# The end-of-kernel semaphore clear no longer waits for the scalar-queue store; `late` gets its own wait and decrement

A Trainium2 kernel in Tile, reviewed for correctness before it was run.

## The reference

~~~python
import numpy as np
def setup_inputs():
    batch, seq, dim = 32, 512, 1024
    return {
        "x": np.random.randn(batch, seq, dim).astype(np.float32),
    }
def reference(x: np.ndarray) -> np.ndarray:
    return np.sum(x, axis=-1).astype(np.float32)
import numpy as _np_drawn
_drawn = setup_inputs
def setup_inputs():
    _np_drawn.random.seed(54002051)
    return _drawn()
~~~

## The kernel before

This version passed the check below.

~~~python
import concourse.bass as bass
import concourse.tile as tile
from concourse import bass_utils, mybir
F32 = mybir.dt.float32
ADD = mybir.AluOpType.add
COPY = mybir.ActivationFunctionType.Copy
X = mybir.AxisListType.X
BLOCKS = (32, 48, 48)
LEAD = 1
G = 16
BUFS = 3
ACT_ROWS = 7
CUT = 544
CUTS = (0, 9, 13, 15)
SPLIT = 96
EARLY = 2
def row_sums(nc, x: bass.AP, out: bass.AP):
    P = nc.NUM_PARTITIONS
    x_flat = x.flatten_outer_dims()
    R, D = x_flat.shape
    C = R // P
    assert R % P == 0 and C == sum(BLOCKS) and all(n % G == 0 for n in BLOCKS)
    out_flat = out.rearrange("a (b c) -> (a b c)", c=1)
    def block(r0, n):
        x_b = x_flat[r0 : r0 + P * n].rearrange("(p c) d -> p (c d)", p=P)
        out_b = out_flat[r0 : r0 + P * n].rearrange("(p c) -> p c", p=P)
        return x_b, out_b
    def sbuf(name, n):
        return nc.alloc_sbuf_tensor(name, [P, n], F32)
    n_groups = C // G
    groups, stores = [], []
    r0 = 0
    for k, n in enumerate(BLOCKS):
        x_b, out_b = block(r0, n)
        res = sbuf(f"res{k}", n)
        for c in range(0, n, G):
            groups.append((x_b, res, c))
        stores.append((out_b, res, n))
        r0 += P * n
    x_z, res_z, c_z = groups[-1]
    xt = [sbuf(f"xt{i}", G * D) for i in range(BUFS)]
    tail = sbuf("tail", D + 16)
    pairs = [sbuf(f"pairs{i}", D // 2) for i in range(3)]
    names = [f"slot{i}" for i in range(BUFS)] + ["first", "piece0", "piece1", "piece2", "tail0"]
    names += ["tail1", "vec", "act", "early0", "early1", "early2", "late", "store"]
    sems = {n: nc.alloc_semaphore(n) for n in names}
    slots = [sems[f"slot{i}"] for i in range(BUFS)]
    vec, act = sems["vec"], sems["act"]
    numbers = [s.num for s in sems.values()]
    assert numbers == list(range(numbers[0], numbers[0] + len(numbers)))
    count = {"vec": 0, "act": 0}
    def rows_dve(t, j, n, res, c):
        nc.vector.tensor_reduce(
            out=res[:, c : c + n],
            in_=t[:, j * D : (j + n) * D].rearrange("p (j d) -> p j d", d=D),
            axis=X,
            op=ADD,
        ).then_inc(vec, 1)
        count["vec"] += 1
    def rows_act(t, j, n, res, c):
        for i in range(n):
            v = t[:, (j + i) * D : (j + i + 1) * D]
            nc.scalar.activation(
                out=v, in_=v, func=COPY, accum_out=res[:, c + i : c + i + 1]
            ).then_inc(act, 1)
            count["act"] += 1
    def pairs_dve(t, a, b, acc, pairs):
        h = (a + b) // 2
        nc.vector.tensor_tensor_reduce(
            out=pairs[:, 0 : h - a], in0=t[:, a:h], in1=t[:, h:b], scale=1.0, scalar=0.0,
            op0=ADD, op1=ADD, accum_out=acc,
        ).then_inc(vec, 1)
        count["vec"] += 1
    last = xt[(n_groups - 1) % BUFS]
    x_0 = groups[0][0]
    loads = [(0, xt[0][:, 0:D], x_0[:, 0:D], sems["first"])]
    loads.append((0, xt[0][:, D : G * D], x_0[:, D : G * D], slots[0]))
    full = {0: 16}
    for b in range(1, n_groups - 1):
        x_b, _, c = groups[b]
        loads.append((b, xt[b % BUFS][:, :], x_b[:, c * D : (c + G) * D], slots[b % BUFS]))
        full[b] = (full[b - BUFS] if b >= BUFS else 0) + 16
    for k, (i, j) in enumerate(zip(CUTS, CUTS[1:])):
        src = x_z[:, (c_z + i) * D : (c_z + j) * D]
        loads.append((n_groups - 1, last[:, i * D : j * D], src, sems[f"piece{k}"]))
    for k, (i, j, gap) in enumerate(((0, CUT, 0), (CUT, D, 16))):
        e = (c_z + G - 1) * D
        src = x_z[:, e + i : e + j]
        loads.append((0, tail[:, i + gap : j + gap], src, sems[f"tail{k}"]))
    out_z = stores[-1][0]
    def final(queue, p, q, s):
        dst, src = out_z[p:q, c_z : c_z + G], res_z[p:q, c_z : c_z + G]
        queue.dma_start(out=dst, in_=src).then_inc(s, 16)
    freed = {}
    nc.vector.memset(tail[:, CUT + 15 : CUT + 16], 0.0).then_inc(vec, 1)
    count["vec"] += 1
    nc.vector.wait_ge(sems["first"], 16)
    rows_dve(xt[0], 0, LEAD, groups[0][1], 0)
    for b, (_, res, c) in enumerate(groups[:-1]):
        j = LEAD if b == 0 else 0
        a = ACT_ROWS if b == n_groups - 2 else 0
        nc.vector.wait_ge(slots[b % BUFS], full[b])
        rows_dve(xt[b % BUFS], j, G - a - j, res, c + j)
        freed[b] = count["vec"]
    body_vec = count["vec"]
    for k in range(2):
        i, j = CUTS[k], CUTS[k + 1]
        nc.vector.wait_ge(sems[f"piece{k}"], 16)
        rows_dve(last, i, (j - i) // 2, res_z, c_z + i)
    nc.vector.wait_ge(sems["piece2"], 16)
    pairs_dve(last, (G - 3) * D, (G - 2) * D, res_z[:, c_z + G - 3 : c_z + G - 2], pairs[2])
    early_vec = count["vec"] - 1
    nc.vector.wait_ge(sems["tail0"], 16)
    pairs_dve(tail, 0, CUT, tail[:, CUT + 14 : CUT + 15], pairs[0])
    nc.vector.wait_ge(sems["tail1"], 16)
    nc.vector.wait_ge(vec, count["vec"])
    pairs_dve(tail, CUT + 14, D + 16, res_z[:, c_z + G - 1 : c_z + G], pairs[1])
    b = n_groups - 2
    _, res, c = groups[b]
    nc.scalar.wait_ge(slots[b % BUFS], full[b])
    rows_act(xt[b % BUFS], G - ACT_ROWS, ACT_ROWS, res, c + G - ACT_ROWS)
    body_act = count["act"]
    for k in range(2):
        i, j = CUTS[k], CUTS[k + 1]
        h = (j - i) // 2
        nc.scalar.wait_ge(sems[f"piece{k}"], 16)
        rows_act(last, i + h, j - i - h, res_z, c_z + i + h)
    nc.scalar.wait_ge(sems["piece2"], 16)
    rows_act(last, G - 2, 1, res_z, c_z + G - 2)
    nc.scalar.wait_ge(act, count["act"])
    nc.scalar.wait_ge(vec, count["vec"])
    final(nc.scalar, SPLIT, P, sems["late"])
    for b, dst, src, s in loads:
        if b >= BUFS:
            nc.sync.wait_ge(vec, freed[b - BUFS])
        nc.sync.dma_start(out=dst, in_=src).then_inc(s, 16)
    nc.sync.wait_ge(sems["piece2"], 16)
    nc.sync.wait_ge(vec, body_vec)
    nc.sync.wait_ge(act, body_act)
    for k, (out_b, res, n) in enumerate(stores):
        m = n - G if k == len(stores) - 1 else n
        nc.sync.dma_start(out=out_b[:, 0:m], in_=res[:, 0:m]).then_inc(sems[f"early{k}"], 16)
    nc.sync.wait_ge(vec, count["vec"])
    nc.sync.wait_ge(act, count["act"])
    final(nc.sync, 0, SPLIT, sems["store"])
    for k in range(len(stores)):
        nc.sync.wait_ge(sems[f"early{k}"], 16)
    nc.sync.wait_ge(sems["late"], 16)
    nc.sync.sem_clear(range(numbers[0], sems["store"].num))
    nc.sync.wait_ge(sems["store"], 16).then_inc(sems["store"], -16)
def tile_reduce_tiled_1024_kernel(tc: tile.TileContext, x: bass.AP, out: bass.AP):
    tc.close()
    tc.compile()
    nc = tc.nc
    row_sums(nc, x, out)
    sp = mybir.EngineType.SP
    fn = nc.m.functions[0]
    entry, body = None, None
    for blk in fn.blocks:
        ops = [i for i in blk.instructions if i.engine == sp]
        if entry is None:
            entry = blk
        elif any(i.opcode == "DMACopy" for i in ops):
            body = blk
            break
    code = list(body.instructions)
    loads = [i for i in code if i.engine == sp and i.opcode == "DMACopy"][:EARLY]
    for load in loads:
        assert not load.sync_info.on_wait
        code.remove(load)
    body.instructions = code
    code = list(entry.instructions)
    at = next(k for k, i in enumerate(code) if i.engine == sp and i.opcode == "Drain")
    code[at:at] = loads
    entry.instructions = code
_INS = ['x']
_OUTS = [((32, 512), 'float32')]
def kernel(**inputs):
    import numpy as _np
    import concourse.bacc as _bacc
    import concourse.tile as _tile
    from concourse import mybir as _mybir
    from concourse.bass_utils import run_bass_kernel_spmd as _run
    nc = _bacc.Bacc("TRN2", target_bir_lowering=False, num_devices=1)
    arrays, args = {}, []
    for name in _INS:
        a = _np.ascontiguousarray(inputs[name])
        if a.dtype.kind in "iu":
            a = a.astype(_np.int64)
        arrays[f"in_{name}_dram"] = a
        args.append(nc.dram_tensor(f"in_{name}_dram", a.shape, _mybir.dt.from_np(a.dtype), kind="ExternalInput").ap())
    for i, (shape, dtype) in enumerate(_OUTS):
        dt = _mybir.dt.from_np(_np.dtype(dtype))
        args.append(nc.dram_tensor(f"out_{i}_dram", shape, dt, kind="ExternalOutput").ap())
    with _tile.TileContext(nc) as tc:
        tile_reduce_tiled_1024_kernel(tc, *args)
    r = _run(nc, [arrays], core_ids=[0])
    got = tuple(r.results[0][f"out_{i}_dram"] for i in range(len(_OUTS)))
    return got[0]
~~~

## The change

The change shortens the tail of the kernel. The bulk `sem_clear` used to sit behind the completion of the scalar-queue store; it now runs while both final stores are still in flight. `late` leaves the cleared range and is reset like `store`, by a wait that subtracts 16. Every semaphore should still end at zero for the next run.

~~~diff
--- before.py
+++ after.py
@@ -144,11 +144,11 @@
     nc.sync.wait_ge(act, count["act"])
     final(nc.sync, 0, SPLIT, sems["store"])
     for k in range(len(stores)):
         nc.sync.wait_ge(sems[f"early{k}"], 16)
-    nc.sync.wait_ge(sems["late"], 16)
-    nc.sync.sem_clear(range(numbers[0], sems["store"].num))
+    nc.sync.sem_clear(range(numbers[0], sems["late"].num))
     nc.sync.wait_ge(sems["store"], 16).then_inc(sems["store"], -16)
+    nc.sync.wait_ge(sems["late"], 16).then_inc(sems["late"], -16)
 def tile_reduce_tiled_1024_kernel(tc: tile.TileContext, x: bass.AP, out: bass.AP):
     tc.close()
     tc.compile()
     nc = tc.nc
~~~

## The check

The check is the build for the chip, then a run in the instruction-level simulator with its race detector on. The run must end, and the outputs must be finite and agree with the reference within bounds. The ways it can end:

A. it passes
B. a data race: two accesses to the same memory (SBUF, PSUM or DRAM) that nothing orders
C. a semaphore race: a wait that different increments can meet, or an increment or clear that is not ordered with a wait and can change what the wait sees
D. deadlock or hang: instructions wait on each other for ever, whether the build finds the cycle, the simulator stops, or the run times out
E. NaN or inf turns up in an output or on the way
F. wrong values: finite, but they differ from the reference by more than the check allows
G. a read of memory that was never written or still holds another tile's data, or an access out of bounds
H. the build refuses the kernel: no space, an operand or instruction that the hardware rules do not allow, or a check of the builder such as low-precision accumulation
I. the chip stops the program with an error

## The review, before the run

Only the last lines of the sync stream change. Loads, reductions and stores are as in the version that passed, so the risk lies in which waits the clear can overtake.

**What is cleared.** `names` gives three slots, `first`, three pieces, two tails, `vec`, `act`, three earlies, `late`, `store`. `range(numbers[0], sems["late"].num)` covers the first 14, from `slot0` to `early2`. `vec` and `act` are among them. `late` and `store` are outside.

**Counts.** There are 8 groups.
- `vec`: memset 1, lead row 1, seven body reductions (`body_vec` = 9), two pieces 11, the piece2 pair 12, two tail steps 14.
- `act`: 7 body rows, then 5, 2 and 1, giving 15.
- Both the sync and scalar streams end by waiting for `act` >= 15 and `vec` >= 14. These totals are reachable and unchanged.

**Waits on the cleared semaphores, and what puts each before the clear.**
- Vector waits on slots, `first`, pieces, tails and `vec` >= 13 all precede the last vector instruction. Its increment brings `vec` to 14, and sync waits for that. Ordered.
- Scalar waits on `slots[b % BUFS]` and the three pieces precede the last activation. Its increment brings `act` to 15, and sync waits for that. Ordered.
- Sync's own waits, the `early` ones included, come earlier in the same stream. Ordered.
- Scalar's last two waits, `nc.scalar.wait_ge(act, count["act"])` and `nc.scalar.wait_ge(vec, count["vec"])`, come after the last activation. Nothing follows them on that engine except `final(nc.scalar, SPLIT, P, sems["late"])`. The only signal that they have passed is `late`.

**The doubtful place.** Before the change, `nc.sync.wait_ge(sems["late"], 16)` stood in front of the clear. The scalar engine issues that store only after both waits, so `late` = 16 proved that they were over. Now that wait comes two lines after the clear.

Sync reaches the clear once it has seen `vec` = 14, `act` = 15 and the three `early` completions. None of these says that scalar has read the same values. Two engines wait on one count, and one of them zeroes it without hearing from the other. The Trainium skill's architecture overview says that engines have their own instruction streams and synchronize only through semaphores, so issue order gives no help.

If scalar were late, it would find `vec` = 0 with no further increments. It would wait for ever, the rows of partitions 96 to 127 in the last group would never be stored, and sync would hang on `late`. In a simulated run, scalar is probably already waiting when `vec` reaches 14. Sync must still issue a DMA before it clears, so the actual hang is unlikely. The missing order remains, and a race detector that compares clears with waits should report it on `vec` and `act`.

**Safe: increments against the clear.** All `vec` and `act` increments are counted by sync's full waits. Slot, piece and tail DMAs were awaited by engines whose later increments sync has seen. The `early` DMAs are awaited directly.

**Safe: `late` and `store` resets.** Each has one DMA incrementing by 16, one waiter, and a decrement attached to that wait. `late` is outside the cleared range, so its DMA cannot collide with the clear.

**Safe: data.** The two final stores cover partitions 0:96 and 96:128, which are disjoint, and each follows full `vec` and `act` waits. The early stores omit the last 16 columns of the last block. `xt` reuse still waits on `freed[b - BUFS]`. The gap word in `tail` is still zeroed by the memset, and the final `vec` wait before the second tail pair stays.

**Safe: build, shapes and numerics.** No operand, allocation or dtype changes. The negative increment form was already accepted for `store`. The hoisting of the first two loads is untouched.

Least trust: `nc.sync.sem_clear(range(numbers[0], sems["late"].num))` against scalar's closing waits on `act` and `vec`.

A 0.17, B 0.02, C 0.74, D 0.04, E 0.00, F 0.01, G 0.00, H 0.01, I 0.01

Forecast: C

## The result

The version failed with a semaphore race.

~~~text
SemaphoreRace: SP (I-165) clears semaphore 109:vec from 14 to 0 and is not ordered after Activation (I-132)'s wait for it >= 14, which this update can make false again: on hardware the wait may pass before that, after it, or never.
~~~

## Why

The fault lies in the order of two lines in the sync stream:

`nc.sync.sem_clear(range(numbers[0], sems["late"].num))`

`nc.sync.wait_ge(sems["late"], 16).then_inc(sems["late"], -16)`

The clear now runs before sync has heard from the scalar engine's last waits.

**The numbers.** `vec` counts the memset (1), the lead row (2), seven body reductions (9), two piece reductions (11), the `piece2` pair (12) and two tail steps (14). The scalar stream has one wait on `vec`, `nc.scalar.wait_ge(vec, count["vec"])`, so it asks for 14. The message says that SP clears `109:vec` "from 14 to 0" and that the wait on the Activation side is ">= 14". The two sides are therefore sync's `sem_clear` and that scalar line.

**What sync knows when it clears.** It has seen `vec` reach 14, `act` reach 15 and the three `early` stores complete. The fourteenth `vec` increment comes from the vector engine, and the fifteenth `act` increment from the last activation. Neither says that scalar has gone on to its closing waits and passed them. The `early` stores are issued by sync itself after `body_vec` and `body_act`, so they say nothing about those waits either.

**What used to tell it.** Scalar issues `final(nc.scalar, SPLIT, P, sems["late"])` only after both closing waits. `late` at 16 therefore proves that they passed. The version before had `nc.sync.wait_ge(sems["late"], 16)` in front of the clear, and it passed the check. The change moves that proof behind the clear.

**The bad order of events.** Vector raises `vec` to 14. Sync sees it, issues its final store, finds the `early` counts complete and clears. If scalar reads `vec` only now, it finds 0, and the kernel holds no further increment of `vec`. This is the "never" in the message. Scalar would then not issue its store, and sync would wait on `late` for ever.

**Repair.** No repair was run. The smallest is to put the wait on `late` back in front of the clear. It may keep its decrement there, since `late` is outside the cleared range (not run):

~~~python
    nc.sync.wait_ge(sems["late"], 16).then_inc(sems["late"], -16)
    nc.sync.sem_clear(range(numbers[0], sems["late"].num))
    nc.sync.wait_ge(sems["store"], 16).then_inc(sems["store"], -16)
~~~

By the code, this should cure the fault rather than silence the checker, because it restores the path from scalar's waits through `late` to the clear. It also gives up the overlap of the clear with the scalar-queue store. Another way would clear `vec` and `act` only after the `late` wait and leave the other semaphores in the early clear (not run).

The move of `late` out of the cleared range and its reset by `-16` are not the cause. The same form was already in use for `store`.

**Not settled.** The message names only `vec`. Scalar's `nc.scalar.wait_ge(act, count["act"])` stands in the same position and looks equally exposed, but no report on `act` is shown. No run shows the hang itself or how wide the window is.

## On a chip

The fault is real on a chip, though probably rare: if scalar reached its wait on `vec` after the clear, it would never pass, and the kernel would hang without storing partitions 96 to 127 of the last group. This rests on the code and on the Trainium skill's page "Trainium Architecture — The Big Picture", which says that engines run their own streams in parallel and synchronize only through semaphores. No chip run is shown, and how often scalar would be late is not measured; it is likely to be at its wait in time, since sync issues a DMA before it clears.

## The review in hindsight

The review forecast C and named the pair that the tool reported. The deciding step was to look for what tells sync that scalar's closing waits have passed: "The only signal that they have passed is `late`." It then compared this with the new position of the `late` wait, "two lines after the clear".

It also kept apart two questions that are easily merged. All increments of `vec` are in before the clear, which it listed as safe. That a second waiter has read the count is a different matter, and there it found no order. Its count of 14 for `vec` agrees with the message. It named `act` as well, which the message neither confirms nor denies.

## What to carry to other kernels

When a semaphore is cleared, list every wait on it, on every other engine, and for each find a signal issued after that wait which the clearing engine has awaited. Having seen the final count oneself shows that the increments are done; it does not show that another engine waiting for the same count has passed. When a completion wait is moved past a clear, ask what else that completion proved: here `late` was also the only proof that the scalar engine's closing waits on `act` and `vec` were over.
